# A change to a kernel

A Trainium2 kernel in Tile. Each change is traced through the code before it is run; then its result is given, and at the end why.

## The inputs

From the reference program:

~~~python
D_MODEL = 2048
BATCH = 1
SEQ = 512
DEPTH = 1
DEC_BATCH = 1
DEC_SEQ = 32
PAST_LEN = 128
CHUNK = 64
MEM_LEN = 256
RET_HEADS = 8
RET_HEAD_DIM = 128
RET_WIDTH = RET_HEADS * RET_HEAD_DIM
GMLP_GROUPS = 4
GMLP_GROUP_DIM = 128
GMLP_WIDTH = GMLP_GROUPS * GMLP_GROUP_DIM
GMLP_CHUNK = 128
XA_HEADS = 4
XA_HEAD_DIM = 128
XA_WIDTH = XA_HEADS * XA_HEAD_DIM
MIX_WIDTH = RET_WIDTH + GMLP_WIDTH + XA_WIDTH
IN_WIDTH = 4 * RET_WIDTH + 3 * GMLP_WIDTH + 2 * XA_WIDTH
ROPE_BASE = 10000.0
EPS = 1e-6
kernel_name = "hybrid_retention_gmlp_memxattn_stream_step"
_first_inputs = setup_inputs
_narrow_inputs = setup_inputs
_drawn_inputs = setup_inputs
def setup_inputs(seed: int = 0) -> dict:
    key = jax.random.key(seed)
    ks = jax.random.split(key, 20)
    f32 = jnp.float32
    nrm = lambda k, shape, scale: jax.random.normal(k, shape, f32) * scale
    return {
        "x_prompt": nrm(ks[0], (BATCH, SEQ, D_MODEL), 1.0),
        "x_sample": nrm(ks[1], (DEC_BATCH, DEC_SEQ, D_MODEL), 1.0),
        "mem_prompt": nrm(ks[2], (BATCH, MEM_LEN, D_MODEL), 1.0),
        "state_ret": nrm(ks[3], (DEPTH, DEC_BATCH, RET_HEADS, RET_HEAD_DIM, RET_HEAD_DIM), 0.5),
        "cache_mem_k": nrm(ks[4], (DEPTH, DEC_BATCH, MEM_LEN, XA_HEADS, XA_HEAD_DIM), 1.0),
        "cache_mem_v": nrm(ks[5], (DEPTH, DEC_BATCH, MEM_LEN, XA_HEADS, XA_HEAD_DIM), 1.0),
        "g_norm": 1.0 + nrm(ks[6], (DEPTH, D_MODEL), 0.02),
        "w_in": nrm(ks[7], (DEPTH, D_MODEL, IN_WIDTH), D_MODEL ** -0.5),
        "g_ret": 1.0 + nrm(ks[8], (DEPTH, RET_WIDTH), 0.02),
        "g_gmlp": 1.0 + nrm(ks[9], (DEPTH, GMLP_WIDTH), 0.02),
        "w_s": nrm(ks[10], (DEPTH, GMLP_GROUPS, GMLP_CHUNK, GMLP_CHUNK), GMLP_CHUNK ** -0.5),
        "b_s": 1.0 + nrm(ks[11], (DEPTH, GMLP_GROUPS, GMLP_CHUNK), 0.02),
        "g_mem": 1.0 + nrm(ks[12], (DEPTH, D_MODEL), 0.02),
        "w_mem_kv": nrm(ks[13], (DEPTH, D_MODEL, 2 * XA_WIDTH), D_MODEL ** -0.5),
        "w_out": nrm(ks[14], (DEPTH, MIX_WIDTH, D_MODEL), MIX_WIDTH ** -0.5),
        "g_final": 1.0 + nrm(ks[15], (D_MODEL,), 0.02),
    }
def setup_inputs(seed=0):
    import zlib
    import numpy as np
    out = dict(_first_inputs(seed))
    spreads = {}
    factors = {}
    for name, (base, spread) in spreads.items():
        noise = np.random.default_rng([zlib.crc32(name.encode()), seed]).standard_normal(out[name].shape)
        drawn = base * np.exp(spread * noise) if base else spread * noise
        out[name] = __import__('jax').numpy.asarray(drawn.astype(out[name].dtype))
    for name, factor in factors.items():
        out[name] = (out[name] * factor).astype(out[name].dtype)
    return out
def setup_inputs(seed=0):
    out = dict(_narrow_inputs(seed))
    wider = {'g_ret': 9.13, 'g_gmlp': 3.22, 'b_s': 11.68, 'g_mem': 3.26, 'g_final': 3.09}
    for name, times in wider.items():
        mean = out[name].mean()
        out[name] = (mean + times * (out[name] - mean)).astype(out[name].dtype)
    return out
def setup_inputs(seed=0):
    import zlib
    import numpy as np
    out = dict(_drawn_inputs(seed))
    spreads = {}
    factors = {}
    for name, (base, spread) in spreads.items():
        noise = np.random.default_rng([zlib.crc32(name.encode()), seed]).standard_normal(out[name].shape)
        drawn = base * np.exp(spread * noise) if base else spread * noise
        out[name] = __import__('jax').numpy.asarray(drawn.astype(out[name].dtype))
    for name, factor in factors.items():
        out[name] = (out[name] * factor).astype(out[name].dtype)
    return out
~~~

## The kernel

This version passes the check below.

~~~python
from contextlib import ExitStack
import concourse.bass as bass
import concourse.tile as tile
from concourse import mybir
from concourse._compat import with_exitstack
F32 = mybir.dt.float32
F32R = mybir.dt.float32r
AF = mybir.ActivationFunctionType
ALU = mybir.AluOpType
AX = mybir.AxisListType
P = 128
D = 2048
KT = 16
TP = 512
TS = 32
T = TP + TS
TH = T // 2
RH = 8
GG = 4
XH = 4
MEM = 256
EPS = 1e-6
DH = 128
C_RQ, C_RK, C_RV, C_RG = 0, 1024, 2048, 3072
C_GU, C_GV, C_GG, C_AQ, C_AG = 4096, 4608, 5120, 5632, 6144
KS = 6
K2 = 2 * KS
KR = KT - K2
GAMMA = [1.0 - 2.0 ** (-5.0 - h) for h in range(RH)]
K_ID, K_TRI, K_COS, K_SIN, K_KA, K_KD, K_KS, K_QD, K_QD2, K_ALL = (
    0, 128, 256, 800, 1344, 1352, 1360, 1368, 1376, 1384)
def constant_table():
    import numpy as np
    f = np.float32
    t = np.zeros((P, K_ALL), f)
    t[:, K_ID:K_ID + P] = np.eye(P, dtype=f)
    j = np.arange(P)
    t[:, K_TRI:K_TRI + P] = (j[:, None] <= j[None, :]).astype(f)
    pos = np.concatenate([np.arange(TP), 128 + np.arange(TS)]).astype(f)
    inv = np.power(f(10000.0), -np.arange(0, DH, 2, dtype=f) / f(DH)).astype(f)
    ang = (pos[None, :] * inv[:, None]).astype(f).astype(np.float64)
    t[:64, K_COS:K_COS + T] = np.cos(ang)
    t[64:, K_COS:K_COS + T] = np.cos(ang)
    t[:64, K_SIN:K_SIN + T] = -np.sin(ang)
    t[64:, K_SIN:K_SIN + T] = np.sin(ang)
    g = np.array(GAMMA, np.float64)[None, :]
    s = DH ** -0.5
    jj = j[:, None].astype(np.float64)
    t[:, K_KA:K_KA + RH] = s * g ** -(jj + 1)
    t[:, K_KD:K_KD + RH] = s * g ** (P - 1 - jj)
    t[:, K_KS:K_KS + RH] = s * g ** (TS - 1 - jj)
    t[:, K_QD:K_QD + RH] = g ** (jj + 1)
    t[:, K_QD2:K_QD2 + RH] = g ** (2 * (jj + 1))
    return t
@with_exitstack
def step_kernel(ctx: ExitStack, tc: tile.TileContext, a, o):
    nc = tc.nc
    xp = a["x_prompt"][0]
    xs = a["x_sample"][0]
    w_in = a["w_in"][0]
    w_out = a["w_out"][0]
    w_kv = a["w_mem_kv"][0]
    def copy(out, in_, scale=1.0):
        nc.scalar.activation(out=out, in_=in_, func=AF.Copy, scale=scale)
    def tt(out, in0, in1, op):
        nc.vector.tensor_tensor(out=out, in0=in0, in1=in1, op=op)
    def stt(out, in0, scalar, in1, op0, op1):
        nc.vector.scalar_tensor_tensor(out=out, in0=in0, scalar=scalar, in1=in1, op0=op0, op1=op1)
    const = ctx.enter_context(tc.tile_pool(name="const", bufs=1))
    wp = ctx.enter_context(tc.tile_pool(name="wp", bufs=3))
    ap = ctx.enter_context(tc.tile_pool(name="ap", bufs=1))
    dp = ctx.enter_context(tc.tile_pool(name="dp", bufs=1, space=bass.MemoryType.DRAM))
    pmm = ctx.enter_context(tc.tile_pool(name="pmm", bufs=2, space=bass.MemoryType.PSUM))
    psm = ctx.enter_context(tc.tile_pool(name="psm", bufs=2, space=bass.MemoryType.PSUM))
    ct = const.tile([P, K_ALL], F32, name="ct")
    gn = const.tile([P, KT], F32, name="gn")
    gm = const.tile([P, KT], F32, name="gm")
    gret = const.tile([P, RH], F32, name="gret")
    mhalf = const.tile([P, 8], F32, name="mhalf")
    ident = ct[:, K_ID:K_ID + P]
    tri = ct[:, K_TRI:K_TRI + P]
    cos = ct[:, K_COS:K_COS + T]
    sin = ct[:, K_SIN:K_SIN + T]
    catd = [dp.tile([P, T], F32, name=f"catd{k}") for k in range(KT)]
    def acc(tag, name):
        return pmm.tile([P, 512], F32, tag=tag, name=name)
    def small(name):
        return psm.tile([P, 1024], F32, tag="sm", name=name)
    def tokens(t):
        return P if t < 4 else TS
    def rsqrt(out, in_, n):
        nc.gpsimd.tensor_tensor(out=out, in0=in_, in1=mhalf[0:n, 0:in_.shape[1]], op=ALU.pow)
    def split(hi, lo, src):
        copy(hi, src)
        tt(lo, src, hi.bitcast(F32), ALU.subtract)
    BLOCKS = ("11", "12", "22", "S1", "S2", "S3", "S4")
    A = {}
    turn = [0]
    def load_weight(src, c0, c1, name):
        parts = []
        for i, (k0, k1) in enumerate(((0, KS), (KS, K2), (K2, KT))):
            r = wp.tile([P, k1 - k0, 2, P], F32, tag="raw" if i < 2 else "rawr", name=f"w{name}_{i}", bufs=3 if i < 2 else 2)
            rows = src[k0 * P:k1 * P, :]
            if c1 == c0 + P:
                nc.sync.dma_start(out=r.rearrange("p k b c -> p k (b c)"),
                                  in_=rows[:, c0:c0 + 2 * P].rearrange("(k p) c -> p k c", p=P))
            else:
                for b, c in enumerate((c0, c1)):
                    nc.sync.dma_start(out=r[:, :, b, :], in_=rows[:, c:c + P].rearrange("(k p) c -> p k c", p=P))
            parts.append(r)
        return parts
    def unit(name, shape=None):
        shape = shape or [P, KS, P]
        return (wp.tile(shape, F32R, tag="whi", name=f"h_{name}"), wp.tile(shape, F32R, tag="wlo", name=f"l_{name}"))
    def rest_unit(r, name):
        hi = wp.tile([P, KR, 2, P], F32R, tag="rhi", name=f"h_{name}", bufs=1)
        lo = wp.tile([P, KR, 2, P], F32R, tag="rlo", name=f"l_{name}", bufs=1)
        split(hi, lo, r)
        return hi, lo
    def passes(w, x):
        return ((w[0], x[0]), (w[0], x[1]), (w[1], x[0]))
    def multiply(ps, w, x, start, stop):
        for k in range(KS):
            for j, (ww, xx) in enumerate(passes(w, x)):
                nc.tensor.matmul(ps[:, 0:TH], lhsT=ww[:, k, :], rhs=xx[:, k, :],
                                 start=start and k == 0 and j == 0, stop=stop and k == KS - 1 and j == 2)
    def multiply_rest(ps, w, b, g, start, stop):
        for k in range(KR):
            for j, (ww, xx) in enumerate(passes(w, A["R"])):
                nc.tensor.matmul(ps[:, 0:TH], lhsT=ww[:, k, b, :], rhs=xx[:, k, g * TH:(g + 1) * TH],
                                 start=start and k == 0 and j == 0, stop=stop and k == KR - 1 and j == 2)
    def project(c0, c1, make, name):
        r1, r2, r3 = load_weight(w_in, c0, c1, name)
        x0, x1 = make(f"{name}_0"), make(f"{name}_1")
        d11, d21, d12, d22 = x0[:, 0:TH], x0[:, TH:T], x1[:, 0:TH], x1[:, TH:T]
        b11, b12, b21, b22 = r1[:, :, 0, :], r1[:, :, 1, :], r2[:, :, 0, :], r2[:, :, 1, :]
        def combine(y, z, n):
            t = wp.tile([P, KS, P], F32, tag="tmp", name=f"{name}{n}", bufs=3)
            tt(t, y, z, ALU.subtract)
            return t
        def ready(src, n):
            u = unit(f"{name}{n}")
            split(u[0], u[1], src)
            return u
        def block(w, b, rest=None):
            turn[0] += 1
            ps = acc("AB"[turn[0] % 2], f"{name}p{turn[0]}")
            multiply(ps, w, A[b], True, rest is None)
            if rest is not None:
                multiply_rest(ps, rr, *rest, False, True)
            return ps[:, 0:TH]
        copy(d11, block(ready(b11, "b11"), "11"))
        t1 = combine(b12, b11, "t1")
        t2 = combine(b22, t1, "t2")
        u2 = wp.tile([P, TH], F32, tag="u2", name=f"{name}u2", bufs=1)
        tt(u2, d11, block(ready(t2, "u2"), "S2"), ALU.add)
        tt(d22, u2, block(ready(combine(b22, b12, "t3"), "u3"), "S3"), ALU.add)
        u = ready(t1, "u1")
        t4 = combine(b21, t2, "t4")
        rr = rest_unit(r3, f"{name}r")
        p5 = block(u, "S1")
        tt(d12, u2, p5, ALU.add)
        tt(d21, d22, block(ready(t4, "u4"), "22", (0, 1)), ALU.add)
        tt(d22, d22, p5, ALU.add)
        tt(d12, d12, block(ready(b22, "b22"), "S4", (1, 0)), ALU.add)
        tt(d11, d11, block(ready(b21, "b21"), "12", (0, 0)), ALU.add)
        turn[0] += 1
        ps = acc("AB"[turn[0] % 2], f"{name}p{turn[0]}")
        multiply_rest(ps, rr, 1, 1, True, True)
        tt(d22, d22, ps[:, 0:TH], ALU.add)
        return x0, x1
    def silu2(x, th):
        nc.scalar.activation(out=th, in_=x, func=AF.Tanh, scale=0.5)
        stt(x, th, 1.0, x, ALU.add, ALU.mult)
    nc.sync.dma_start(out=ct[:, 0:K_COS], in_=a["table"][:, 0:K_COS])
    nc.vector.memset(mhalf, -0.5)
    with nc.allow_non_contiguous_dma(reason="small vectors"):
        nc.scalar.dma_start(out=gm, in_=a["g_mem"][0].rearrange("(k p) -> p k", p=P))
        nc.scalar.dma_start(out=gn, in_=a["g_norm"][0].rearrange("(k p) -> p k", p=P))
        nc.scalar.dma_start(out=gret, in_=a["g_ret"][0].rearrange("(k p) -> p k", p=P))
    with tc.tile_pool(name="mkv", bufs=1) as mkv:
        mkT_p = mkv.tile([P, XH, MEM], F32, name="mkT_p")
        mv_p = mkv.tile([P, 2, 512], F32, name="mv_p")
        with tc.tile_pool(name="pa", bufs=1) as pa:
            tags = ["S2h", "S2l", "S3h", "S3l", "S4h", "S4l"]
            mm_ = [ap.tile([P, 3, 2, MEM], F32R, tag=tags[i], name=f"mm{i}") for i in range(6)]
            mem = [pa.tile([P, D], F32, tag="x", name=f"mem{m}", bufs=2) for m in range(2)]
            def mean_square_rsqrt(x, n, name):
                st = pa.tile([P, 4], F32, tag="xst", name=f"st_{name}", bufs=8)
                junk = ap.tile([P, D], mybir.dt.bfloat16, tag="11h", name=f"junk_{name}")
                nc.scalar.activation(out=junk[0:n], in_=x, func=AF.Square, accum_out=st[0:n, 0:1])
                nc.vector.tensor_scalar(out=st[0:n, 1:2], in0=st[0:n, 0:1], scalar1=1.0 / D, scalar2=EPS,
                                        op0=ALU.mult, op1=ALU.add)
                rsqrt(st[0:n, 2:3], st[0:n, 1:2], n)
                return st[0:n, 2:3]
            def load_mem(q):
                for m in range(2):
                    nc.sync.dma_start(out=mem[m][:, q * 1024:(q + 1) * 1024],
                                      in_=a["mem_prompt"][0, m * P:(m + 1) * P, q * 1024:(q + 1) * 1024])
            def transpose_mem(q):
                for m in range(2):
                    ps = small(f"ps_m{m}_{q}")
                    ms = slice(m * P, (m + 1) * P)
                    for i in range(8):
                        nc.tensor.transpose(ps[:, i * P:(i + 1) * P], mem[m][:, (8 * q + i) * P:(8 * q + i + 1) * P], ident)
                    for i in range(8):
                        k = 8 * q + i
                        hi, lo = mm_[k // 3][:, k % 3, 0, ms], mm_[k // 3][:, k % 3, 1, ms]
                        copy(hi, ps[:, i * P:(i + 1) * P], scale=gm[:, k:k + 1])
                        stt(lo, ps[:, i * P:(i + 1) * P], gm[:, k:k + 1], hi.bitcast(F32), ALU.mult, ALU.subtract)
            def load_x(t):
                n = tokens(t)
                x = pa.tile([P, D], F32, tag="x", name=f"x{t}", bufs=2)
                nc.sync.dma_start(out=x[0:n], in_=xp[t * P:(t + 1) * P, :] if t < 4 else xs)
                return x
            def raw_block(b, tag, pool):
                return pool.tile([P, KS, TH], F32, tag=tag, name=f"raw{b}", bufs=2 if tag == "x" else 1)
            raw = {"11": raw_block("11", "S1h", ap), "21": raw_block("21", "S1l", ap),
                   "12": raw_block("12", "22h", ap), "22": raw_block("22", "r", pa)}
            def norm_x(t, x):
                n = tokens(t)
                r = mean_square_rsqrt(x[0:n], n, f"x{t}")
                nc.vector.tensor_scalar(out=x[0:n], in0=x[0:n], scalar1=r, scalar2=None, op0=ALU.mult)
                first, last = t * P, t * P + n
                for k0, k1 in ((0, KS), (KS, K2), (K2, KT)):
                    ps = small(f"ps_x{t}_{k0}")
                    pv = ps[:, 0:(k1 - k0) * P].rearrange("p (k i) -> p k i", i=P)
                    for k in range(k0, k1):
                        nc.tensor.transpose(pv[:, k - k0, 0:n], x[0:n, k * P:(k + 1) * P], ident[0:n, 0:n])
                    def put(dst, c0, c1):
                        tt(dst, pv[:, :, c0 - first:c1 - first],
                           gn[:, k0:k1].unsqueeze(2).to_broadcast([P, k1 - k0, c1 - c0]), ALU.mult)
                    if k0 == K2:
                        rest = wp.tile([P, KR, P], F32, tag="tmp", name=f"rest{t}", bufs=3)[:, :, 0:n]
                        put(rest, first, last)
                        split(A["R"][0][:, :, first:last], A["R"][1][:, :, first:last], rest)
                        continue
                    for b, c0, c1 in (("11" if k0 == 0 else "12", 0, TH), ("21" if k0 == 0 else "22", TH, T)):
                        e0, e1 = max(c0, first), min(c1, last)
                        if e0 < e1:
                            put(raw[b][:, :, e0 - c0:e1 - c0], e0, e1)
            def kv_units(n):
                r1, r2, r3 = load_weight(w_kv, n * 256, n * 256 + P, f"kv{n}")
                for i, r in enumerate((r1, r2)):
                    for u in range(2):
                        w = unit(f"kv{n}{i}{u}", [P, 3, 256])
                        split(w[0], w[1], r[:, 3 * u:3 * u + 3].rearrange("p k b c -> p k (b c)"))
                        yield KS * i + 3 * u, 3, w
                hi, lo = rest_unit(r3, f"kv{n}r")
                yield K2, KR, (hi.rearrange("p k b c -> p k (b c)"), lo.rearrange("p k b c -> p k (b c)"))
            def multiply_kv(ps, k0, m, w):
                for kk in range(m):
                    k = k0 + kk
                    for m in range(2):
                        ms = slice(m * P, (m + 1) * P)
                        for j, (mi, ww) in enumerate(((0, 0), (0, 1), (1, 0))):
                            nc.tensor.matmul(ps[m][:, 0:256], lhsT=mm_[k // 3][:, k % 3, mi, ms],
                                             rhs=w[ww][:, kk, :], start=(k == 0 and j == 0), stop=(k == KT - 1 and j == 2))
            def keys_to_T(dst, src_sb, name):
                ps = small(f"kT_{name}")
                for h in range(XH):
                    for m in range(2):
                        nc.tensor.transpose(ps[:, h * MEM + m * P:h * MEM + (m + 1) * P],
                                            src_sb[:, m, h * P:(h + 1) * P], ident)
                for h in range(2):
                    copy(dst[:, 2 * h:2 * h + 2, :], ps[:, h * 512:(h + 1) * 512].rearrange("p (h m) -> p h m", h=2))
            def block(b):
                A[b] = [ap.tile([P, KS, TH], F32R, tag=f"{b}{u}", name=f"A{b}{u}") for u in "hl"]
                split(A[b][0], A[b][1], raw[b])
            A["R"] = [ap.tile([P, KR, T], F32R, tag=f"R{u}", name=f"AR{u}") for u in "hl"]
            mk = wp.tile([P, 2, 512], F32, tag="rawr", name="mk", bufs=2)
            load_mem(0)
            rm = None
            for n in range(4):
                ps = [acc(tag, f"kv{tag}{n}") for tag in "AB"]
                for i, (k0, m, w) in enumerate(kv_units(n)):
                    if n == 0 and i == 0:
                        load_mem(1)
                        transpose_mem(0)
                    if n == 0 and i == 2:
                        transpose_mem(1)
                        rm = [mean_square_rsqrt(mem[m], P, f"m{m}") for m in range(2)]
                    multiply_kv(ps, k0, m, w)
                dst = mk if n < 2 else mv_p
                for m in range(2):
                    copy(dst[:, m, (n % 2) * 256:(n % 2 + 1) * 256], ps[m][:, 0:256], scale=rm[m])
                if n == 1:
                    nc.sync.dma_start(out=o["cache_k"][0, 0].rearrange("(m p) h d -> p m (h d)", p=P), in_=mk)
                    keys_to_T(mkT_p, mk, "p")
                if n == 3:
                    nc.sync.dma_start(out=o["cache_v"][0, 0].rearrange("(m p) h d -> p m (h d)", p=P), in_=mv_p)
                norm_x(n, load_x(n))
            norm_x(4, load_x(4))
            block("11")
            block("12")
            raw["S1"] = raw_block("S1", "22l", ap)
            tt(raw["S1"], raw["21"], raw["22"], ALU.add)
            raw["S2"] = raw_block("S2", "x", pa)
            tt(raw["S2"], raw["S1"], raw["11"], ALU.subtract)
            raw["S3"] = raw_block("S3", "x", pa)
            tt(raw["S3"], raw["11"], raw["21"], ALU.subtract)
            block("S2")
            block("S1")
            raw["S4"] = raw_block("S4", "x", pa)
            tt(raw["S4"], raw["12"], raw["S2"], ALU.subtract)
            block("22")
            block("S3")
            block("S4")
            nc.scalar.dma_start(out=ct[:, K_COS:], in_=a["table"][:, K_COS:])
            nc.vector.tensor_scalar(out=gret, in0=gret, scalar1=0.5, scalar2=None, op0=ALU.mult)
        with tc.tile_pool(name="px", bufs=1) as px:
            mkT_s = px.tile([P, XH, MEM], F32, name="mkT_s")
            mv_s = px.tile([P, 2, 512], F32, name="mv_s")
            ck = wp.tile([P, 2, 512], F32, tag="rawr", name="ck", bufs=2)
            nc.sync.dma_start(out=ck, in_=a["cache_mem_k"][0, 0].rearrange("(m p) h d -> p m (h d)", p=P))
            nc.sync.dma_start(out=mv_s, in_=a["cache_mem_v"][0, 0].rearrange("(m p) h d -> p m (h d)", p=P))
            keys_to_T(mkT_s, ck, "s")
            for h in range(XH):
                aq, sg = project(C_AQ + h * P, C_AG + h * P,
                                 lambda name: px.tile([P, T], F32, tag="X", name=f"X{name}", bufs=3), f"xa{h}")
                silu2(sg, px.tile([P, T], F32, tag="th", name=f"xth{h}"))
                pr = px.tile([P, 5, MEM], F32, tag="pr", name=f"pr{h}")
                st = px.tile([P, 3, 5], F32, tag="st", name=f"st{h}", bufs=2)
                for (t0, t1) in ((0, 4), (4, 5)):
                    n = tokens(t0)
                    ps = small(f"sc{h}_{t0}")
                    for t in range(t0, t1):
                        kk = mkT_p if t < 4 else mkT_s
                        nc.tensor.matmul(ps[0:n, (t - t0) * MEM:(t - t0 + 1) * MEM],
                                         lhsT=aq[:, t * P:t * P + n], rhs=kk[:, h, :], start=True, stop=True)
                    nc.vector.tensor_reduce(
                        out=st[0:n, 0, t0:t1],
                        in_=ps[0:n, 0:(t1 - t0) * MEM].rearrange("p (t m) -> p t m", m=MEM),
                        axis=AX.X, op=ALU.max, negate=True)
                    nc.vector.tensor_scalar(out=st[0:n, 0, t0:t1], in0=st[0:n, 0, t0:t1], scalar1=DH ** -0.5,
                                            scalar2=None, op0=ALU.mult)
                    for t in range(t0, t1):
                        nc.scalar.activation(out=pr[0:n, t, :], in_=ps[0:n, (t - t0) * MEM:(t - t0 + 1) * MEM],
                                             func=AF.Exp, bias=st[0:n, 0, t:t + 1], scale=DH ** -0.5,
                                             accum_out=st[0:n, 1, t:t + 1])
                    nc.vector.reciprocal(out=st[0:n, 2, t0:t1], in_=st[0:n, 1, t0:t1])
                    for t in range(t0, t1):
                        nc.vector.tensor_scalar(out=pr[0:n, t, :], in0=pr[0:n, t, :], scalar1=st[0:n, 2, t:t + 1],
                                                scalar2=0.5, op0=ALU.mult, op1=ALU.mult)
                pT = []
                for m in range(2):
                    ps = small(f"pT_ps{h}_{m}")
                    for t in range(5):
                        n = tokens(t)
                        nc.tensor.transpose(ps[:, t * P:t * P + n], pr[0:n, t, m * P:(m + 1) * P], ident[0:n, 0:n])
                    pT.append(px.tile([P, T], F32, tag="pT", name=f"pT{h}{m}", bufs=2))
                    copy(pT[m], ps[:, 0:T])
                ps = small(f"ao{h}")
                hs = slice(h * P, (h + 1) * P)
                for m in range(2):
                    nc.tensor.matmul(ps[:, 0:TP], lhsT=mv_p[:, m, hs], rhs=pT[m][:, 0:TP], start=(m == 0), stop=(m == 1))
                for m in range(2):
                    nc.tensor.matmul(ps[:, TP:T], lhsT=mv_s[:, m, hs], rhs=pT[m][:, TP:T], start=(m == 0), stop=(m == 1))
                tt(sg, ps[:, 0:T], sg, ALU.mult)
                nc.sync.dma_start(out=catd[12 + h], in_=sg)
    with tc.tile_pool(name="pr", bufs=1) as pr_:
        stats = [pr_.tile([P, 5, 8], F32, name=f"stats{i}") for i in range(2)]
        for s_ in stats:
            nc.vector.memset(s_, 1.0)
        def tmp(name):
            return pr_.tile([P, 5, P], F32, tag="tmp", name=name, bufs=3)
        def flat(t):
            return t.rearrange("p t e -> p (t e)")[:, 0:T]
        def rope(x, name):
            sw = flat(tmp(f"sw_{name}"))
            copy(sw[0:64], x[64:128])
            copy(sw[64:128], x[0:64])
            tt(x, x, cos, ALU.mult)
            tt(sw, sw, sin, ALU.mult)
            tt(x, x, sw, ALU.add)
        for h in range(RH):
            gam = GAMMA[h]
            q, k = project(C_RQ + h * P, C_RK + h * P,
                           lambda name: pr_.tile([P, T], F32, tag="qk", name=f"X{name}", bufs=4), f"qk{h}")
            rope(q, f"q{h}")
            rope(k, f"k{h}")
            ps = small(f"s{h}")
            for t in range(5):
                n = tokens(t)
                nc.tensor.matmul(ps[0:n, t * P:t * P + n], lhsT=k[:, t * P:t * P + n], rhs=q[:, t * P:t * P + n],
                                 start=True, stop=True)
            sT = flat(tmp(f"sT{h}"))
            stt(sT[:, 0:TP].rearrange("p (t i) -> p t i", t=4), ps[:, 0:TP].rearrange("p (t i) -> p t i", t=4),
                ct[:, K_KA + h:K_KA + h + 1], tri.unsqueeze(1).to_broadcast([P, 4, P]), ALU.mult, ALU.mult)
            stt(sT[0:TS, TP:T], ps[0:TS, TP:T], ct[0:TS, K_KA + h:K_KA + h + 1], tri[0:TS, 0:TS], ALU.mult, ALU.mult)
            pk = small(f"pk{h}")
            for t in range(5):
                n = tokens(t)
                nc.tensor.transpose(pk[0:n, t * P:(t + 1) * P], k[:, t * P:t * P + n], ident)
            kN = pr_.tile([P, 5, P], F32, tag="kn", name=f"kN{h}")
            copy(kN[:, 0:4, :], pk[:, 0:512].rearrange("p (t e) -> p t e", t=4), scale=ct[:, K_KD + h:K_KD + h + 1])
            copy(kN[0:TS, 4, :], pk[0:TS, 512:640], scale=ct[0:TS, K_KS + h:K_KS + h + 1])
            x, sg = project(C_RV + h * P, C_RG + h * P,
                            lambda name: pr_.tile([P, T], F32, tag="vg", name=f"X{name}", bufs=3), f"vg{h}")
            pv = small(f"pv{h}")
            for t in range(5):
                n = tokens(t)
                nc.tensor.transpose(pv[0:n, t * P:(t + 1) * P], x[:, t * P:t * P + n], ident)
            v = pr_.tile([P, 5, P], F32, tag="v", name=f"vN{h}", bufs=2)
            copy(v[:, 0:4, :], pv[:, 0:512].rearrange("p (t e) -> p t e", t=4))
            copy(v[0:TS, 4, :], pv[0:TS, 512:640])
            silu2(sg, flat(tmp(f"th{h}")))
            pu = small(f"pu{h}")
            for t in range(5):
                n = tokens(t)
                nc.tensor.matmul(pu[:, t * P:(t + 1) * P], lhsT=kN[0:n, t, :], rhs=v[0:n, t, :], start=True, stop=True)
            S = pr_.tile([P, 6, P], F32, tag="S", name=f"S{h}")
            nc.sync.dma_start(out=S[:, 4, :], in_=a["state_ret"][0, 0, h])
            copy(S[:, 0, :], pu[:, 0:P])
            for t in range(1, 4):
                stt(S[:, t, :], S[:, t - 1, :], gam ** P, pu[:, t * P:(t + 1) * P], ALU.mult, ALU.add)
            stt(S[:, 5, :], S[:, 4, :], gam ** TS, pu[:, 512:640], ALU.mult, ALU.add)
            nc.sync.dma_start(out=o["state_p"][0, 0, h], in_=S[:, 3, :])
            nc.sync.dma_start(out=o["state_s"][0, 0, h], in_=S[:, 5, :])
            po = small(f"po{h}")
            for t in range(5):
                n = tokens(t)
                nc.tensor.matmul(po[0:n, t * P:(t + 1) * P], lhsT=sT[0:n, t * P:t * P + n], rhs=v[0:n, t, :],
                                 start=True, stop=(t == 0))
                if t > 0:
                    nc.tensor.matmul(po[0:n, t * P:(t + 1) * P], lhsT=q[:, t * P:t * P + n],
                                     rhs=S[:, t - 1 if t < 4 else 4, :], start=False, stop=True)
            s_ = stats[h % 2]
            bn = pr_.tile([P, 5, 6], F32, tag="bn", name=f"bn{h}", bufs=2)
            for t in range(5):
                n = tokens(t)
                nc.vector.bn_stats(out=bn[0:n, t, :], in_=po[0:n, t * P:(t + 1) * P])
                nc.vector.bn_aggr(out=s_[0:n, t, 0:2], in_=bn[0:n, t, :])
            nc.vector.tensor_scalar(out=s_[:, :, 2], in0=s_[:, :, 1], scalar1=ct[:, K_QD2 + h:K_QD2 + h + 1],
                                    scalar2=EPS, op0=ALU.mult, op1=ALU.add)
            rsqrt(s_[:, :, 3], s_[:, :, 2], P)
            nc.vector.tensor_scalar(out=s_[:, :, 4], in0=s_[:, :, 3], scalar1=ct[:, K_QD + h:K_QD + h + 1],
                                    scalar2=None, op0=ALU.mult)
            on = tmp(f"on{h}")
            for t in range(5):
                n = tokens(t)
                nc.vector.tensor_scalar(out=on[0:n, t, :], in0=po[0:n, t * P:(t + 1) * P], scalar1=s_[0:n, t, 0:1],
                                        scalar2=s_[0:n, t, 4:5], op0=ALU.subtract, op1=ALU.mult)
            pt = small(f"pt{h}")
            for t in range(5):
                n = tokens(t)
                nc.tensor.transpose(pt[:, t * P:t * P + n], on[0:n, t, :], ident[0:n, 0:n])
            stt(sg, pt[:, 0:T], gret[:, h:h + 1], sg, ALU.mult, ALU.mult)
            nc.sync.dma_start(out=catd[h], in_=sg)
    slots = (("11", (0, 1, 2)), ("S2", (3, 4, 5)), ("S1", (6, 7, 12)), ("S3", (13, 14, 15)), ("S4", (8, 9, 10)), ("22", (11,)))
    chi, clo = {}, {}
    with tc.tile_pool(name="pg", bufs=1) as pg:
        gg_bc = pg.tile([P, 512], F32, name="gg_bc")
        bs_bc = pg.tile([P, 512], F32, name="bs_bc")
        wsT = pg.tile([P, GG, P], F32, name="wsT")
        gvN = pg.tile([P, 5, 512], F32, name="gvN")
        ws = pg.tile([P, GG, P], F32, tag="s", name="ws")
        nc.sync.dma_start(out=ws, in_=a["w_s"][0].rearrange("g i j -> i g j"))
        nc.scalar.dma_start(out=gg_bc, in_=a["g_gmlp"].to_broadcast([P, 512]))
        nc.scalar.dma_start(out=bs_bc, in_=a["b_s"][0:1].rearrange("o g i -> o (g i)").to_broadcast([P, 512]))
        ps = small("wsT_ps")
        for g in range(GG):
            nc.tensor.transpose(ps[:, g * P:(g + 1) * P], ws[:, g, :], ident)
        tt(wsT, ps[:, 0:512].rearrange("p (g i) -> p g i", g=GG), tri.unsqueeze(1).to_broadcast([P, GG, P]), ALU.mult)
        def make(name):
            return pg.tile([P, T], F32, tag="X", name=f"X{name}", bufs=5)
        gvT = []
        for u in range(2):
            gvT += project(C_GV + u * 256, C_GV + u * 256 + P, make, f"gv{u}")
        for t in range(5):
            n = tokens(t)
            pv = small(f"gv{t}")
            for g in range(GG):
                nc.tensor.transpose(pv[0:n, g * P:(g + 1) * P], gvT[g][:, t * P:t * P + n], ident)
            bn = pg.tile([P, 12], F32, tag="bn", name=f"gbn{t}", bufs=2)
            nc.vector.bn_stats(out=bn[0:n, 0:6], in_=pv[0:n, 0:512])
            nc.vector.bn_aggr(out=bn[0:n, 6:8], in_=bn[0:n, 0:6])
            nc.vector.tensor_scalar(out=bn[0:n, 8:9], in0=bn[0:n, 7:8], scalar1=EPS, scalar2=None, op0=ALU.add)
            rsqrt(bn[0:n, 9:10], bn[0:n, 8:9], n)
            nc.vector.tensor_scalar(out=gvN[0:n, t, :], in0=pv[0:n, 0:512], scalar1=bn[0:n, 6:7],
                                    scalar2=bn[0:n, 9:10], op0=ALU.subtract, op1=ALU.mult)
            tt(gvN[0:n, t, :], gvN[0:n, t, :], gg_bc[0:n], ALU.mult)
        nc.sync.dma_start(out=o["state_v"][0, 0], in_=gvN[0:TS, 4, :])
        for g in range(GG):
            gu, gate = project(C_GU + g * P, C_GG + g * P, make, f"gg{g}")
            if g == 3:
                for b, ks in slots:
                    hi = ap.tile([P, 3, T], F32R, tag=f"{b}h", name=f"C{b}h")
                    lo = ap.tile([P, 3, T], F32R, tag=f"{b}l", name=f"C{b}l")
                    for i, k in enumerate(ks):
                        chi[k], clo[k] = hi[:, i, :], lo[:, i, :]
                for k in (0, 1, 2, 3, 4, 5, 12, 13, 14, 15, 6, 7, 8, 9, 10):
                    back = wp.tile([P, T], F32, tag="tmp", name=f"back{k}", bufs=3)
                    nc.sync.dma_start(out=back, in_=catd[k])
                    split(chi[k], clo[k], back)
            silu2(gate, pg.tile([P, T], F32, tag="th", name=f"gth{g}"))
            sp = small(f"sp{g}")
            for t in range(5):
                n = tokens(t)
                nc.tensor.matmul(sp[:, t * P:t * P + n], lhsT=gvN[0:n, t, g * P:(g + 1) * P], rhs=wsT[0:n, g, 0:n],
                                 start=True, stop=True)
            s = pg.tile([P, T], F32, tag="s", name=f"s{g}")
            b = bs_bc[:, g * P:(g + 1) * P]
            tt(s[:, 0:TP].rearrange("p (t i) -> p t i", t=4), sp[:, 0:TP].rearrange("p (t i) -> p t i", t=4),
               b.unsqueeze(1).to_broadcast([P, 4, P]), ALU.add)
            tt(s[:, TP:T], sp[:, TP:T], b[:, 0:TS], ALU.add)
            stt(gu, gu, 0.5, s, ALU.mult, ALU.mult)
            tt(gate, gu, gate, ALU.mult)
            if g < 3:
                nc.sync.dma_start(out=catd[8 + g], in_=gate)
            else:
                split(chi[11], clo[11], gate)
    with tc.tile_pool(name="po", bufs=1) as po_:
        gf = ap.tile([P, D], F32, tag="Rl", name="gf")
        zs = ap.tile([TS, D], F32, tag="Rh", name="zs")
        nc.scalar.dma_start(out=gf, in_=a["g_final"].unsqueeze(0).to_broadcast([P, D]))
        zp = po_.tile([P, 4, D], F32, name="zp")
        z = [zp[:, t, :] for t in range(4)] + [zs]
        yTs = ap.tile([P, 3, T], F32, tag="12h", name="yTs")
        ss = [po_.tile([P, 5, 8], F32, name=f"ss{i}") for i in range(2)]
        for s_ in ss:
            nc.vector.memset(s_, 1.0)
        def residual(f, parts, t0, t1):
            yT = yTs[:, turn[0] % 3, :]
            turn[0] += 1
            at = 0
            for ps, w in parts:
                copy(yT[:, at:at + w], ps[:, 0:w])
                at += w
            pt = small(f"yp{f}_{t0}")
            for t in range(t0, t1):
                n = tokens(t)
                b = (t - t0) * P
                nc.tensor.transpose(pt[0:n, b:b + P], yT[:, b:b + n], ident)
            cs = slice(f * P, (f + 1) * P)
            m = min(t1, 4) - t0
            tt(zp[:, t0:t0 + m, cs], pt[:, 0:m * P].rearrange("p (t e) -> p t e", t=m), zp[:, t0:t0 + m, cs], ALU.add)
            if t1 == 5:
                tt(zs[:, cs], pt[0:TS, m * P:(m + 1) * P], zs[:, cs], ALU.add)
        def gather(fp, t0, t1):
            fs = slice(fp * 256, (fp + 1) * 256)
            for t in range(t0, t1):
                n = tokens(t)
                junk = po_.tile([P, 256], mybir.dt.bfloat16, tag="junk", name=f"junk{fp}{t}", bufs=2)
                nc.scalar.activation(out=junk[0:n], in_=z[t][0:n, fs], func=AF.Square,
                                     accum_out=ss[t // 2 > 0][0:n, t, fp:fp + 1])
            m = min(t1, 4)
            tt(zp[:, t0:m, fs], zp[:, t0:m, fs], gf[:, fs].unsqueeze(1).to_broadcast([P, m - t0, 256]), ALU.mult)
            if t1 == 5:
                tt(zs[:, fs], zs[:, fs], gf[0:TS, fs], ALU.mult)
        def finish(i, t0, t1):
            fin = po_.tile([P, 3, 5], F32, name=f"fin{i}")
            u = slice(t0, t1)
            nc.vector.tensor_reduce(out=fin[:, 0, u], in_=ss[i][:, u, :], axis=AX.X, op=ALU.add)
            nc.vector.tensor_scalar(out=fin[:, 1, u], in0=fin[:, 0, u], scalar1=1.0 / D, scalar2=EPS,
                                    op0=ALU.mult, op1=ALU.add)
            rsqrt(fin[:, 2, u], fin[:, 1, u], P)
            for t in range(t0, t1):
                n = tokens(t)
                if t % 2 == 0:
                    nc.vector.tensor_scalar(out=z[t][0:n], in0=z[t][0:n], scalar1=fin[0:n, 2, t:t + 1], scalar2=None,
                                            op0=ALU.mult)
                else:
                    copy(z[t][0:n], z[t][0:n], scale=fin[0:n, 2, t:t + 1])
                dst = o["y_p"][0, t * P:(t + 1) * P, :] if t < 4 else o["y_s"][0]
                nc.sync.dma_start(out=dst, in_=z[t][0:n])
        def column_units(r, c, rr, name):
            out = []
            for i in range(2):
                w = unit(f"{name}{i}")
                split(w[0], w[1], r[i][:, :, c, :])
                out.append(w)
            return ([(k, out[0][0][:, k, :], out[0][1][:, k, :]) for k in range(KS)]
                    + [(k, rr[0][:, k - K2, c, :], rr[1][:, k - K2, c, :]) for k in range(K2, KT)]
                    + [(k, out[1][0][:, k - KS, :], out[1][1][:, k - KS, :]) for k in range(KS, K2)])
        def product(parts, units):
            for i, (k, hi, lo) in enumerate(units):
                for j, (ww, xx) in enumerate(((hi, chi), (hi, clo), (lo, chi))):
                    for ps, c0, c1 in parts:
                        nc.tensor.matmul(ps[:, 0:c1 - c0], lhsT=ww, rhs=xx[k][:, c0:c1],
                                         start=(i == 0 and j == 0), stop=(i == KT - 1 and j == 2))
        for fp in range(8):
            fs = slice(fp * 256, (fp + 1) * 256)
            r = load_weight(w_out, fp * 256, fp * 256 + P, f"o{fp}")
            nc.sync.dma_start(out=zp[:, :, fs], in_=xp[:, fs].rearrange("(t p) c -> p t c", p=P))
            nc.sync.dma_start(out=zs[:, fs], in_=xs[:, fs])
            rr = rest_unit(r[2], f"o{fp}r")
            if fp < 7:
                for c in range(2):
                    f = 2 * fp + c
                    ps = [acc(tag, f"op{tag}{f}") for tag in "AB"]
                    product([(ps[0], 0, TH), (ps[1], TH, T)], column_units(r, c, rr, f"o{f}"))
                    residual(f, [(ps[0], TH), (ps[1], TH)], 0, 5)
                gather(fp, 0, 5)
            else:
                units = [column_units(r, c, rr, f"o{2 * fp + c}") for c in range(2)]
                for g, (t0, t1) in enumerate(((0, 2), (2, 5))):
                    for c in range(2):
                        f = 2 * fp + c
                        ps = acc("AB"[g], f"op{g}{f}")
                        c0, c1 = t0 * P, min(t1 * P, T)
                        product([(ps, c0, c1)], units[c])
                        residual(f, [(ps, c1 - c0)], t0, t1)
                    gather(fp, t0, t1)
                    finish(g, t0, t1)
_INS = ["x_prompt", "x_sample", "mem_prompt", "state_ret", "cache_mem_k", "cache_mem_v", "g_norm", "w_in", "g_ret",
        "g_gmlp", "w_s", "b_s", "g_mem", "w_mem_kv", "w_out", "g_final"]
_OUTS = [("y_p", (1, 512, 2048)), ("y_s", (1, 32, 2048)), ("state_p", (1, 1, 8, 128, 128)),
         ("cache_k", (1, 1, 256, 4, 128)), ("cache_v", (1, 1, 256, 4, 128)),
         ("state_s", (1, 1, 8, 128, 128)), ("state_v", (1, 1, 32, 512))]
def kernel(**inputs):
    import numpy as np
    import concourse.bacc as bacc
    from concourse.bass_utils import run_bass_kernel_spmd
    nc = bacc.Bacc("TRN2", target_bir_lowering=False, num_devices=1)
    arrays, a, o = {}, {}, {}
    for name in _INS + ["table"]:
        v = constant_table() if name == "table" else np.ascontiguousarray(inputs[name])
        arrays[f"in_{name}"] = v
        a[name] = nc.dram_tensor(f"in_{name}", v.shape, mybir.dt.from_np(v.dtype), kind="ExternalInput").ap()
    for name, shape in _OUTS:
        o[name] = nc.dram_tensor(f"out_{name}", shape, F32, kind="ExternalOutput").ap()
    with tile.TileContext(nc) as tc:
        step_kernel(tc, a, o)
    r = run_bass_kernel_spmd(nc, [arrays], core_ids=[0])
    return tuple(r.results[0][f"out_{name}"] for name, _ in _OUTS)
~~~

## The check

Each version is built for the chip and then run in the instruction-level simulator with its race detector on. The run must end, and the outputs must be finite and agree with the reference within bounds. A version can fail by a data race, a semaphore race, a deadlock, NaN or inf, wrong values, a read of memory that it has not written, or a refusal by the build. The simulator fills memory that was never written with NaN and refuses most reads of bytes that still belong to an earlier tile. Tile gives a tile its slot at its first write; tiles of one tag take their slots in the order in which the code first writes them, while other ready work may be reordered; a deadlock over slots is found when the kernel is built.

## Change 1, to the kernel above

~~~diff
--- before.py
+++ after.py
@@ -129,7 +129,7 @@
             for j, (ww, xx) in enumerate(passes(w, A["R"])):
                 nc.tensor.matmul(ps[:, 0:TH], lhsT=ww[:, k, b, :], rhs=xx[:, k, g * TH:(g + 1) * TH],
                                  start=start and k == 0 and j == 0, stop=stop and k == KR - 1 and j == 2)
-    def project(c0, c1, make, name):
+    def project(c0, c1, make, name, other=iter(())):
         r1, r2, r3 = load_weight(w_in, c0, c1, name)
         x0, x1 = make(f"{name}_0"), make(f"{name}_1")
         d11, d21, d12, d22 = x0[:, 0:TH], x0[:, TH:T], x1[:, 0:TH], x1[:, TH:T]
@@ -153,21 +153,35 @@
         t1 = combine(b12, b11, "t1")
         t2 = combine(b22, t1, "t2")
         u2 = wp.tile([P, TH], F32, tag="u2", name=f"{name}u2", bufs=1)
-        tt(u2, d11, block(ready(t2, "u2"), "S2"), ALU.add)
-        tt(d22, u2, block(ready(combine(b22, b12, "t3"), "u3"), "S3"), ALU.add)
+        u = ready(t2, "u2")
+        next(other, None)
+        tt(u2, d11, block(u, "S2"), ALU.add)
+        u = ready(combine(b22, b12, "t3"), "u3")
+        next(other, None)
+        tt(d22, u2, block(u, "S3"), ALU.add)
         u = ready(t1, "u1")
         t4 = combine(b21, t2, "t4")
         rr = rest_unit(r3, f"{name}r")
+        next(other, None)
         p5 = block(u, "S1")
         tt(d12, u2, p5, ALU.add)
-        tt(d21, d22, block(ready(t4, "u4"), "22", (0, 1)), ALU.add)
+        u = ready(t4, "u4")
+        next(other, None)
+        tt(d21, d22, block(u, "22", (0, 1)), ALU.add)
         tt(d22, d22, p5, ALU.add)
-        tt(d12, d12, block(ready(b22, "b22"), "S4", (1, 0)), ALU.add)
-        tt(d11, d11, block(ready(b21, "b21"), "12", (0, 0)), ALU.add)
+        u = ready(b22, "b22")
+        next(other, None)
+        tt(d12, d12, block(u, "S4", (1, 0)), ALU.add)
+        u = ready(b21, "b21")
+        next(other, None)
+        tt(d11, d11, block(u, "12", (0, 0)), ALU.add)
+        next(other, None)
         turn[0] += 1
         ps = acc("AB"[turn[0] % 2], f"{name}p{turn[0]}")
         multiply_rest(ps, rr, 1, 1, True, True)
         tt(d22, d22, ps[:, 0:TH], ALU.add)
+        for _ in other:
+            pass
         return x0, x1
     def silu2(x, th):
         nc.scalar.activation(out=th, in_=x, func=AF.Tanh, scale=0.5)
@@ -315,10 +329,9 @@
             nc.sync.dma_start(out=ck, in_=a["cache_mem_k"][0, 0].rearrange("(m p) h d -> p m (h d)", p=P))
             nc.sync.dma_start(out=mv_s, in_=a["cache_mem_v"][0, 0].rearrange("(m p) h d -> p m (h d)", p=P))
             keys_to_T(mkT_s, ck, "s")
-            for h in range(XH):
-                aq, sg = project(C_AQ + h * P, C_AG + h * P,
-                                 lambda name: px.tile([P, T], F32, tag="X", name=f"X{name}", bufs=3), f"xa{h}")
+            def attend(h, aq, sg):
                 silu2(sg, px.tile([P, T], F32, tag="th", name=f"xth{h}"))
+                yield
                 pr = px.tile([P, 5, MEM], F32, tag="pr", name=f"pr{h}")
                 st = px.tile([P, 3, 5], F32, tag="st", name=f"st{h}", bufs=2)
                 for (t0, t1) in ((0, 4), (4, 5)):
@@ -342,14 +355,18 @@
                     for t in range(t0, t1):
                         nc.vector.tensor_scalar(out=pr[0:n, t, :], in0=pr[0:n, t, :], scalar1=st[0:n, 2, t:t + 1],
                                                 scalar2=0.5, op0=ALU.mult, op1=ALU.mult)
+                yield
+                yield
+                yield
                 pT = []
                 for m in range(2):
                     ps = small(f"pT_ps{h}_{m}")
                     for t in range(5):
                         n = tokens(t)
                         nc.tensor.transpose(ps[:, t * P:t * P + n], pr[0:n, t, m * P:(m + 1) * P], ident[0:n, 0:n])
-                    pT.append(px.tile([P, T], F32, tag="pT", name=f"pT{h}{m}", bufs=2))
+                    pT.append(px.tile([P, T], F32, tag=("pT", "th")[m], name=f"pT{h}{m}"))
                     copy(pT[m], ps[:, 0:T])
+                yield
                 ps = small(f"ao{h}")
                 hs = slice(h * P, (h + 1) * P)
                 for m in range(2):
@@ -358,6 +375,13 @@
                     nc.tensor.matmul(ps[:, TP:T], lhsT=mv_s[:, m, hs], rhs=pT[m][:, TP:T], start=(m == 0), stop=(m == 1))
                 tt(sg, ps[:, 0:T], sg, ALU.mult)
                 nc.sync.dma_start(out=catd[12 + h], in_=sg)
+            other = iter(())
+            for h in range(XH):
+                aq, sg = project(C_AQ + h * P, C_AG + h * P,
+                                 lambda name: px.tile([P, T], F32, tag="X", name=f"X{name}", bufs=4), f"xa{h}", other)
+                other = attend(h, aq, sg)
+            for _ in other:
+                pass
     with tc.tile_pool(name="pr", bufs=1) as pr_:
         stats = [pr_.tile([P, 5, 8], F32, name=f"stats{i}") for i in range(2)]
         for s_ in stats:
@@ -373,12 +397,14 @@
             tt(x, x, cos, ALU.mult)
             tt(sw, sw, sin, ALU.mult)
             tt(x, x, sw, ALU.add)
-        for h in range(RH):
-            gam = GAMMA[h]
-            q, k = project(C_RQ + h * P, C_RK + h * P,
-                           lambda name: pr_.tile([P, T], F32, tag="qk", name=f"X{name}", bufs=4), f"qk{h}")
+        first_kn = pr_.tile([P, 5, P], F32, tag="kn", name="kN0")
+        first_v = pr_.tile([P, 5, P], F32, tag="v", name="vN0", bufs=2)
+        kept = {}
+        def scores(h, q, k):
             rope(q, f"q{h}")
             rope(k, f"k{h}")
+            for _ in range(4):
+                yield
             ps = small(f"s{h}")
             for t in range(5):
                 n = tokens(t)
@@ -388,23 +414,28 @@
             stt(sT[:, 0:TP].rearrange("p (t i) -> p t i", t=4), ps[:, 0:TP].rearrange("p (t i) -> p t i", t=4),
                 ct[:, K_KA + h:K_KA + h + 1], tri.unsqueeze(1).to_broadcast([P, 4, P]), ALU.mult, ALU.mult)
             stt(sT[0:TS, TP:T], ps[0:TS, TP:T], ct[0:TS, K_KA + h:K_KA + h + 1], tri[0:TS, 0:TS], ALU.mult, ALU.mult)
+            yield
             pk = small(f"pk{h}")
             for t in range(5):
                 n = tokens(t)
                 nc.tensor.transpose(pk[0:n, t * P:(t + 1) * P], k[:, t * P:t * P + n], ident)
-            kN = pr_.tile([P, 5, P], F32, tag="kn", name=f"kN{h}")
+            kN = pr_.tile([P, 5, P], F32, tag="kn", name=f"kN{h}") if h else first_kn
             copy(kN[:, 0:4, :], pk[:, 0:512].rearrange("p (t e) -> p t e", t=4), scale=ct[:, K_KD + h:K_KD + h + 1])
             copy(kN[0:TS, 4, :], pk[0:TS, 512:640], scale=ct[0:TS, K_KS + h:K_KS + h + 1])
-            x, sg = project(C_RV + h * P, C_RG + h * P,
-                            lambda name: pr_.tile([P, T], F32, tag="vg", name=f"X{name}", bufs=3), f"vg{h}")
+            kept[h] = (q, sT, kN)
+        def retain(h, x, sg):
+            q, sT, kN = kept.pop(h)
+            gam = GAMMA[h]
+            silu2(sg, flat(tmp(f"th{h}")))
+            yield
             pv = small(f"pv{h}")
             for t in range(5):
                 n = tokens(t)
                 nc.tensor.transpose(pv[0:n, t * P:(t + 1) * P], x[:, t * P:t * P + n], ident)
-            v = pr_.tile([P, 5, P], F32, tag="v", name=f"vN{h}", bufs=2)
+            v = pr_.tile([P, 5, P], F32, tag="v", name=f"vN{h}", bufs=2) if h else first_v
             copy(v[:, 0:4, :], pv[:, 0:512].rearrange("p (t e) -> p t e", t=4))
             copy(v[0:TS, 4, :], pv[0:TS, 512:640])
-            silu2(sg, flat(tmp(f"th{h}")))
+            yield
             pu = small(f"pu{h}")
             for t in range(5):
                 n = tokens(t)
@@ -417,6 +448,8 @@
             stt(S[:, 5, :], S[:, 4, :], gam ** TS, pu[:, 512:640], ALU.mult, ALU.add)
             nc.sync.dma_start(out=o["state_p"][0, 0, h], in_=S[:, 3, :])
             nc.sync.dma_start(out=o["state_s"][0, 0, h], in_=S[:, 5, :])
+            yield
+            yield
             po = small(f"po{h}")
             for t in range(5):
                 n = tokens(t)
@@ -441,32 +474,43 @@
                 n = tokens(t)
                 nc.vector.tensor_scalar(out=on[0:n, t, :], in0=po[0:n, t * P:(t + 1) * P], scalar1=s_[0:n, t, 0:1],
                                         scalar2=s_[0:n, t, 4:5], op0=ALU.subtract, op1=ALU.mult)
+            yield
+            yield
             pt = small(f"pt{h}")
             for t in range(5):
                 n = tokens(t)
                 nc.tensor.transpose(pt[:, t * P:t * P + n], on[0:n, t, :], ident[0:n, 0:n])
             stt(sg, pt[:, 0:T], gret[:, h:h + 1], sg, ALU.mult, ALU.mult)
             nc.sync.dma_start(out=catd[h], in_=sg)
+        other = iter(())
+        for h in range(RH):
+            q, k = project(C_RQ + h * P, C_RK + h * P,
+                           lambda name: pr_.tile([P, T], F32, tag="qk", name=f"X{name}", bufs=4), f"qk{h}", other)
+            x, sg = project(C_RV + h * P, C_RG + h * P,
+                            lambda name: pr_.tile([P, T], F32, tag="vg", name=f"X{name}", bufs=3), f"vg{h}", scores(h, q, k))
+            other = retain(h, x, sg)
+        for _ in other:
+            pass
     slots = (("11", (0, 1, 2)), ("S2", (3, 4, 5)), ("S1", (6, 7, 12)), ("S3", (13, 14, 15)), ("S4", (8, 9, 10)), ("22", (11,)))
     chi, clo = {}, {}
     with tc.tile_pool(name="pg", bufs=1) as pg:
         gg_bc = pg.tile([P, 512], F32, name="gg_bc")
         bs_bc = pg.tile([P, 512], F32, name="bs_bc")
         wsT = pg.tile([P, GG, P], F32, name="wsT")
-        gvN = pg.tile([P, 5, 512], F32, name="gvN")
         ws = pg.tile([P, GG, P], F32, tag="s", name="ws")
         nc.sync.dma_start(out=ws, in_=a["w_s"][0].rearrange("g i j -> i g j"))
         nc.scalar.dma_start(out=gg_bc, in_=a["g_gmlp"].to_broadcast([P, 512]))
         nc.scalar.dma_start(out=bs_bc, in_=a["b_s"][0:1].rearrange("o g i -> o (g i)").to_broadcast([P, 512]))
-        ps = small("wsT_ps")
-        for g in range(GG):
-            nc.tensor.transpose(ps[:, g * P:(g + 1) * P], ws[:, g, :], ident)
-        tt(wsT, ps[:, 0:512].rearrange("p (g i) -> p g i", g=GG), tri.unsqueeze(1).to_broadcast([P, GG, P]), ALU.mult)
         def make(name):
             return pg.tile([P, T], F32, tag="X", name=f"X{name}", bufs=5)
         gvT = []
         for u in range(2):
             gvT += project(C_GV + u * 256, C_GV + u * 256 + P, make, f"gv{u}")
+        gvN = pg.tile([P, 5, 512], F32, name="gvN")
+        ps = small("wsT_ps")
+        for g in range(GG):
+            nc.tensor.transpose(ps[:, g * P:(g + 1) * P], ws[:, g, :], ident)
+        tt(wsT, ps[:, 0:512].rearrange("p (g i) -> p g i", g=GG), tri.unsqueeze(1).to_broadcast([P, GG, P]), ALU.mult)
         for t in range(5):
             n = tokens(t)
             pv = small(f"gv{t}")
~~~

### Trace

1. The diff, hunk by hunk.
 - `project` gains `other=iter(())`.
 - Seven `next(other, None)` calls and a closing `for _ in other: pass` enter `project`. `ready(...)` moves out of the call arguments.
 - The attention body becomes generator `attend`. `pT` tiles use tags "pT" and "th", one buffer each, and "X" goes from 3 to 4 buffers.
 - The retention body splits into `scores` and `retain`, joined by `kept`. `first_kn` and `first_v` are declared early, and `silu2` moves ahead of the `pv` transposes.
 - In `pg`, `gvN` and the `wsT` transposes move after the two projections.

2. `project`. Python formerly evaluated `ready(t2, "u2")`, then `block`, then the add. Now `u = ready(t2, "u2")`, one slice of foreign code, `block(u, "S2")`. Is a wrong unit multiplied anywhere? The sequence of `u` is t2/S2, t3/S3, t1/S1, t4/22, b22/S4, b21/12, and each `u` is consumed before it is rebound. The products are those of the passing code. `rr` is a closure variable assigned before `block(u, "22", (0, 1))`, its first use.

3. Slots of `wp`. Units in "whi"/"wlo" are first written in the order b11, u2, u3, u1, u4, b22, b21, as before. "tmp" holds t1, t2, t3, and t4 needs a fourth slot. By then t3 has been split into u3 and t1 into u1, both earlier in the code. The generators allocate nothing from `wp`, so this order is undisturbed.

4. PSUM. "A" and "B" have two 2 KiB buffers each, which is 4 banks. "sm" has two of 4 KiB, the other 4 banks. `p5` stays live through `block(u, "22", ...)`, and a slice runs between. Does that slice take an "A" or "B" tile? `attend`, `scores` and `retain` call only `small`. Does an "sm" tile stay live over a yield? `sc` is read by Exp before the yield, and `pT_ps` by `copy(pT[m], ps[:, 0:T])`. `s{h}` is read by both `stt`, `pk` by the `kN` copies, `pv` by the `v` copies, and `pu` by the S chain. `po` is read by the five `on` operations and `pt` by the last `stt`. None crosses.

5. The attention generator has five yields, hence six segments, against seven `next` calls plus the drain. Trip h=0: `other` is empty, and `attend(0, aq, sg)` is only created. Trip h=1: `project` writes X10 (d11), then the first `next` runs silu of head 0. The S3 call runs scores and softmax. Segments 3 and 4 are empty. The b22 call runs the transposes and the b21 call runs the output and the DMA. Head 3 is drained by the loop placed inside `with ... px`, so `mkT_s`, `mv_s` and `mkT_p` are still open.

6. "X": during project(1) the live tiles are X00, X01, X10 and X11, four for four buffers. Project(2) replaces X00 and X01, whose last accesses (`lhsT=aq` and the catd DMA) were emitted in project(1). So no first write waits on code that follows it. With the old 3 buffers X11 would have waited on a user that may come later; bufs=4 closes that.

7. "th", one buffer: xth0, pT01, xth1, pT11. xth0 is last read by the `stt` in `silu2`, two segments before pT01 is written. pT01 is last read by the `ao0` matmuls, before xth1. Both are `[P, T]` F32. "pT": pT00 is last read in `ao0`, before pT10. "pr" is rewritten only after both transposes of the previous head. Space: X gains 2176 bytes and pT loses 2176, so the total is unchanged.

8. The retention handover. `scores(h, q, k)` passes into the vg project, which drains it, so `kept[h] = (q, sT, kN)` is set before `retain(h)` reaches `kept.pop(h)` on its first `next` in qk(h+1). The last one, retain(7), is drained inside `pr_`. `gam` is set inside `retain`, and `h` is a parameter, so no late binding occurs.

9. "tmp" of `pr_`, three buffers: sw_q0, sw_k0, sT0, th0, on0, sw_q1, sw_k1, sT1. sT0 lives until `po0`. th0 takes a sw slot and on0 the other or th0's. With strict rotation sw_q1 takes sT0's slot, and `po0` was emitted in qk(1), before scores(1). th1 then comes after on0's transposes in every rotation. No cycle.

10. "qk", four: in qk(1), q0, k0, q1 and k1 are live. In qk(2), q0 was last used in `po0` and k0 in `pk0`, both earlier. "vg", three: x0 and sg0 finish in retain(0) within qk(1), before vg(1) writes. "kn", one: kN0 is read by `pu0` in qk(1), and kN1 is written in vg(1). "v", two, and "S", one, are used within one `retain`. `first_kn` and `first_v` only name the h=0 tiles early. They get slots at their first write and the conditional picks them exactly once.

11. Are bytes read before being written? `copy(kN[0:TS, 4, :], ...)` and `lhsT=kN[0:n, t, :]` agree on 32 rows. `sT[0:n, t*P:t*P+n]` covers what both `stt` wrote. `silu2(sg, ...)` before `pv` reads sg after its last `tt(d22, d22, ps...)`, and x is untouched by it. `rope` reads cos and sin, loaded in the earlier scope.

12. Accumulation in `po`: start=True for column block t, then start=False. The Trainium skill's PSUM page says that `first_mm` clears bits over the whole bank, so the next block's start must follow the prior add. The emitted matmul order within `po` is unchanged. S is now formed two slices sooner relative to it, so the second matmul waits less than before. A start for another "sm" tile lies in other banks.

13. The sync queue: load_weight DMAs of project h+1 now precede the catd and state DMAs of head h. Could a weight load wait for something behind it? "raw" and "rawr" slots are freed by splits and combines of the previous project, none of which needs those later DMAs. catd is read back only in `pg`, and Tile orders those reads on the written tiles.

14. `pg`: `ws` (tag "s") is now held through two projections, while `s0` comes later, after the `wsT` transposes. In SBUF the projections take tiles of "X" and `wp` only. `wsT` is written before `sp{g}` and `gvN` before its first use. The sizes are unchanged. The gv projections use the exhausted default iterator, where `next` returns None harmlessly.

15. Engine legality: pT at tag "th" is written by ScalarE and read by TensorE as F32, as before. No operand form is new, and gpsimd still touches only SBUF.

16. Weighing: no fault was found. The riskiest new access is the first write of pT{h}1 into the "th" slot, closed by `stt(x, th, ...)` preceding it and the `ao{h}` matmuls preceding xth{h+1}. Next is sT kept across a project, closed by `po` preceding `scores(h+1)`. The forecast is a pass, with some doubt left to the scheduler's reordering.

Verdict before the run: it passes the check (chance of passing: 88 in 100).

### Result

The version passed the check.

## Why change 1 passed

A near version deadlocked:

~~~text
DeadlockException: Deadlock detected!
Tile gf_8478 (needed by I-8480, InstDMACopy from kernel.py::558) is waiting for a slot of tag 'Rl' of pool 'ap' (bufs=1); all of that tag's slots are held by ARl_119.
Tile zs_8479 (needed by I-8494, InstDMACopy from kernel.py::628) is waiting for a slot of tag 'Rh' of pool 'ap' (bufs=1); all of that tag's slots are held by ARh_118.
Tile pT01_1386 (needed by I-1387, InstActivation from kernel.py::64) is waiting for a slot of tag 'pT' of pool 'px' (bufs=1); all of that tag's slots are held by pT00_1378.
[cut]
~~~

From that version to this one (the hunks that bear on the fault; 6 others are left out):

~~~diff
--- before.py
+++ after.py
@@ -364,5 +365,5 @@
                         n = tokens(t)
                         nc.tensor.transpose(ps[:, t * P:t * P + n], pr[0:n, t, m * P:(m + 1) * P], ident[0:n, 0:n])
-                    pT.append(px.tile([P, T], F32, tag="pT", name=f"pT{h}{m}", bufs=1))
+                    pT.append(px.tile([P, T], F32, tag=("pT", "th")[m], name=f"pT{h}{m}"))
                     copy(pT[m], ps[:, 0:T])
                 yield
~~~

The easiest place to break is `pT`. `attend` builds both halves before either is consumed: the `ao{h}` matmuls read `pT[0]` and `pT[1]` after the loop. Two slots must therefore be held at once, while the change gives up `bufs=2`.

The line that keeps it right is `tag=("pT", "th")[m]`. Half 1 goes into the "th" slot, whose former owner `xth{h}` was last read by the `stt` in `silu2`, in the first segment.

The near version wrote `tag="pT"` with `bufs=1` for both halves. Its message names this directly: `pT01_1386` waits for tag 'pT', held by `pT00_1378`. `pT00` is freed only by the `ao0` matmuls that read it, and the last of these, the m=0 product into `ps[:, TP:T]`, is written behind an m=1 product that needs `pT01`.

The `gf`/`Rl` and `zs`/`Rh` lines are likely consequences. `ARl` and `ARh` are read by every later `project`, so they cannot be released behind the stall.

The deciding rule, a tile waits while all slots of its tag are held, comes from the message and the stated Tile slot behaviour. The deadlock is found at build, so nothing of the near version reaches a chip. The other differing lines were not run separately.

The trace in hindsight. Step 7 decided it: it lists xth0, pT01, xth1, pT11 on the one "th" slot and places each last read before the next write. It did not spell out that the halves overlap.

Step 7 is false in "two segments before pT01 is written": `silu2` is segment 1 and the transposes are segment 5, so four.

Step 6 is false in "With the old 3 buffers X11 would have waited on a user that may come later": X11 is first written by `tt(d22, u2, ...)`, after the S3 `next`, which emits the last read of X00 (`lhsT=aq`). That user comes earlier.

Step 10 is false in "in qk(1), q0, k0, q1 and k1 are live": k0 is last read by the `pk0` transposes, which `scores(0)` emits within vg(0), so only q0 of the older pair is still unread in qk(1).

The pass settles the doubt about reordering for this build.

To carry over. When a body is split into generator slices and a tag loses a buffer, list the tiles of that tag still unread at each first write, and check that the slot's holder has its last reader earlier in the code.
